# A change to a kernel

A Trainium2 kernel in raw Bass. Each change is traced through the code before it is run; then its result is given, and at the end why.

## The inputs

From the reference program:

~~~python
D_MODEL = 1024
BATCH = 1
SEQ = 1024
DEPTH = 1
MEM_LEN = 256
EPS = 1e-6
NEG = -1e30
MAX_POS_OFFSET = 4096
MLA_HEADS = 4
MLA_NOPE = 64
MLA_ROPE = 32
MLA_V = 64
MLA_Q_RANK = 192
MLA_KV_RANK = 128
MLA_OUT = MLA_HEADS * MLA_V
ROPE_THETA = 10000.0
LRU_WIDTH = 512
LRU_BLOCKS = 8
LRU_BLOCK = LRU_WIDTH // LRU_BLOCKS
CONV_W = 4
LRU_C = 8.0
DIFF_HEADS = 4
DIFF_DK = 32
DIFF_DV = 2 * DIFF_DK
DIFF_QK = DIFF_HEADS * 2 * DIFF_DK
DIFF_OUT = DIFF_HEADS * DIFF_DV
MIX_WIDTH = MLA_OUT + LRU_WIDTH + DIFF_OUT
IN_SPLITS = (
    MLA_Q_RANK,
    MLA_Q_RANK + MLA_KV_RANK,
    MLA_Q_RANK + MLA_KV_RANK + MLA_ROPE,
    MLA_Q_RANK + MLA_KV_RANK + MLA_ROPE + LRU_WIDTH,
    MLA_Q_RANK + MLA_KV_RANK + MLA_ROPE + 2 * LRU_WIDTH,
    MLA_Q_RANK + MLA_KV_RANK + MLA_ROPE + 2 * LRU_WIDTH + DIFF_QK,
    MLA_Q_RANK + MLA_KV_RANK + MLA_ROPE + 2 * LRU_WIDTH + 2 * DIFF_QK,
)
N_BUCKETS = 32
MAX_DIST = 128
CROSS_HEADS = 4
CROSS_DH = D_MODEL // CROSS_HEADS
~~~

The reference program's inputs, by name, type and shape:

~~~text
x: float32 [1, 1024, 1024]
mem: float32 [1, 256, 1024]
positions: int32 [1, 1024]
rel_bias: float32 [32, 4]
norm_mix: float32 [1, 1024]
w_in: float32 [1, 1024, 2144]
mla_q_norm: float32 [1, 192]
mla_w_uq: float32 [1, 192, 384]
mla_kv_norm: float32 [1, 128]
mla_w_ukv: float32 [1, 128, 512]
lru_conv_w: float32 [1, 4, 512]
lru_conv_b: float32 [1, 512]
lru_w_a: float32 [1, 8, 64, 64]
lru_b_a: float32 [1, 8, 64]
lru_w_x: float32 [1, 8, 64, 64]
lru_b_x: float32 [1, 8, 64]
lru_lambda: float32 [1, 512]
diff_lambda: float32 [1, 4, 32]
diff_norm: float32 [1, 64]
out_norm_mla: float32 [1, 256]
out_norm_lru: float32 [1, 512]
w_out: float32 [1, 1024, 1024]
norm_cross: float32 [1, 1024]
norm_mem: float32 [1, 1024]
w_cq: float32 [1, 1024, 1024]
w_ckv: float32 [1, 1024, 2048]
w_co: float32 [1, 1024, 1024]
norm_ffn: float32 [1, 1024]
peer_w_q: float32 [1, 1024, 1024]
peer_keys: float32 [1, 2, 128, 64]
peer_u: float32 [1, 16384, 1024]
peer_v: float32 [1, 16384, 1024]
norm_final: float32 [1024]
~~~

## The kernel

This version passes the check below. Parts that the changes do not touch are left out, as marked.

~~~python
import math
from contextlib import ExitStack
import concourse.bass as bass
import numpy as np
from concourse import mybir
F32 = mybir.dt.float32
I32 = mybir.dt.int32
U32 = mybir.dt.uint32
ALU = mybir.AluOpType
ACT = mybir.ActivationFunctionType
AX_X = mybir.AxisListType.X
P = 128
D = 1024
KT = D // P
SEQ = 1024
NB = SEQ // P
MEM = 256
MT = MEM // P
EPS = 1e-6
NEG = -1e30
MLA_H, NOPE, ROPE, MLA_V = 4, 64, 32, 64
Q_RANK, KV_RANK = 192, 128
MLA_SCALE = 1.0 / math.sqrt(NOPE + ROPE)
ROPE_THETA = 10000.0
LRU_W, LRU_G, CONV_W = 512, 64, 4
LT = LRU_W // P
DIFF_H, DK, DV = 4, 32, 64
# ... lines 28 to 32 left out
HEADS, NKEYS, TOPK = 8, 128, 16
EXPERTS = HEADS * TOPK
HALF = 512
# ... lines 36 to 40 left out
MEM_SLICES = 4 * KT
# ... lines 42 to 47 left out
COL, N_COLS = {}, 0
# ... lines 49 to 221 left out
GATE_LAG = 1
DIAG_LAG = STEP + 2
SUM_LAG = STEP + 5
# ... lines 225 to 229 left out
NEAR = 4
# ... lines 231 to 234 left out
def program(nc, x, wstream, columns, w_uq, w_ukv, w_gates, keys_t, ffn_gain, final_gain, mem, positions, pos_cols,
            rel_bias, diff_lambda, peer_u, peer_v, out):
    with ExitStack() as ctx:
        def sb(name, shape, dt=F32):
            return ctx.enter_context(nc.sbuf_tensor(name, shape, dt))
        def pb(name, cols):
            return ctx.enter_context(nc.psum_tensor(name, [P, cols], F32))
# ... lines 242 to 246 left out
        ident = sb("ident", [P, P])
        ones = sb("ones", [P, P])
# ... lines 249 to 251 left out
        wukv = sb("wukv", [P, 2, MLA_H * NOPE])
        wgate = sb("wgate", [P, 2, LT, P])
        keys = sb("keys", [P, 2 * NKEYS])
        mem_k = sb("mem_k", [P, KT, MEM])
        mem_v = sb("mem_v", [P, MT, D])
        k_mla = sb("k_mla", [NOPE + ROPE, MLA_H, SEQ])
        v_mla = sb("v_mla", [P, NB, MLA_H * MLA_V])
        k_diff = sb("k_diff", [P, 2, SEQ])
# ... lines 260 to 266 stand in the diff
        e1 = sb("e1", [P, D])
        pT = sb("pT", [P, KT, P])
        bias_t = sb("bias_t", [P, 2, SEQ])
# ... lines 270 to 286 left out
        dots = sb("dots", [P, EXPERTS])
# ... lines 288 to 294 left out
        latent_n = feat_a[:, 3 * P:6 * P].rearrange("p (a t) -> p a t", a=3)
# ... lines 296 to 300 left out
        lru_x = e0[:, 0:512].rearrange("p (a t) -> p a t", a=LT)
        lru_a = e0[:, 512:1024].rearrange("p (a t) -> p a t", a=LT)
        lru_t = e1[:, 0:512].rearrange("p (a t) -> p a t", a=LT)
# ... lines 304 to 315 left out
        near = SEQ - P
        curve = [rows[:, 2 * h:2 * h + 2, :].rearrange("p a c -> p (a c)") for h in range(DIFF_H + 1)]
        ahead = rows[:, 13, :]
        away_i, away, by_away = rows[:, 13, 0:1], rows[:, 13, 1:2], rows[:, 13, 2:2 + DIFF_H]
        limits, reached = rows[:, 13, 64:65 + BUCKETS], rows[:, 13, 128:129 + BUCKETS]
# ... lines 321 to 332 stand in the diff
        packed = nc.dram_tensor("packed", (BLOCK_SLICES // 2, P, 2 * HALF), F32, kind="Internal").ap()
        rope_d = nc.dram_tensor("rope_rows", (2, ROPE, SEQ), F32, kind="Internal").ap()
        cols_in, rows_in, pos_in, mem_in = sem("cols_in"), sem("rows_in"), sem("pos_in"), sem("mem_in")
# ... lines 336 to 342 left out
        dve_step, act_step, pool_step = sem("dve_step"), sem("act_step"), sem("pool_step")
        prep_step, out_step, any_step, top_step = (sem(n) for n in ("prep_step", "out_step", "any_step", "top_step"))
        cleared = sem("cleared")
        pre = {n: sem("pre_" + n) for n in
               ("square", "xs", "turned", "memT", "k_out", "v_out", "abs", "exp", "lamsum",
                "lamexp", "rope_arg", "rope_done", "rope_stored", "band", "stored", "flag", "steps", "limits", "on_diag", "curve_ps",
                "curve", "blank", "decays", "spread")}
# ... lines 350 to 353 left out
        proj_out = [sem(f"proj_out{g}") for g in range(5)]
        lat_sq, lat_sum, lat_n = sem("lat_sq"), sem("lat_sum"), sem("lat_n")
        up_q, up_k, up_v, q_swap, q_nope, q_rope, k_rope, kv_out = (sem(n) for n in (
# ... lines 357 to 361 left out
        p_turned, pT_made, pv_ps = sem("p_turned"), sem("pT_made"), sem("pv_ps")
# ... lines 363 to 365 left out
        c_ps, c_max, c_exp, c_norm, c_turned, c_pT, co_ps, co_out = (sem(n) for n in (
# ... lines 367 to 373 left out
        u_used, v_used = sem("u_used"), sem("v_used")
# ... lines 375 to 377 left out
        class Steps:
# ... lines 379 to 382 left out
            def note(self, ins):
                ins.then_inc(self.sem, 1)
                self.n += 1
            def settle(self, eng):
                eng.wait_ge(self.sem, self.origin + self.n)
            def run(self, eng, ins):
                self.note(ins)
                self.settle(eng)
# ... lines 391 to 394 left out
        def bc(ap, shape):
            return ap.broadcast_to(shape)
# ... lines 397 to 425 left out
            def run(self, front, b):
                for name, self.first, self.last in spans():
                    if name in front:
                        if self.bp is not None:
                            self.ahead = iter(self.stops[self.body][name])
                        self.part(0)
                        front[name](b)
                self.to(FRONT_END)
# ... lines 434 to 444 left out
        def ends_block(bp, p, at):
            return p == at and not (isinstance(bp, int) and bp == 0)
# ... lines 447 to 455 stand in the diff
        block = ctx.enter_context(nc.Block())
        @block.sync
        def _(sp):
            def load_pair(i, n):
                ge(sp, w_used, n - 2 * W_RING + 2)
                dst = w_ring[:, slot_of(n), :]
                if n < MEM_SLICES + BLOCK_SLICES:
                    dst, src = dst.rearrange("p (s c) -> p s c", s=2), wstream[i:i + 2].rearrange("s p c -> p s c")
                else:
                    src = packed[(i - MEM_SLICES) // 2]
                sp.dma_start(dst, src).then_inc(w_landed[slot_of(n)], 16)
            def pack(first, last):
                for i in range(first, last):
                    src = wstream[MEM_SLICES + 2 * i:MEM_SLICES + 2 * i + 2].rearrange("s p c -> p s c")
# ... lines 470 to 477 left out
            for t in range(MT):
                sp.dma_start(mem_x[t][:, :], mem[t * P:(t + 1) * P, :]).then_inc(mem_in, 16)
# ... lines 480 to 482 left out
            sp.dma_start(wuq[0:Q_RANK - P, 1, :], w_uq[0:Q_RANK - P, 1, :]).then_inc(consts_in, 16)
            sp.dma_start(wukv[:, :, :], w_ukv).then_inc(consts_in, 16)
            sp.dma_start(wgate[:, :, :, :], w_gates).then_inc(consts_in, 16)
# ... lines 486 to 496 left out
            def store_curves():
                sp.wait_ge(pre["blank"], DIFF_H + 2)
                sp.wait_ge(pre["curve"], DIFF_H)
                for h in range(DIFF_H, -1, -1):
                    sp.dma_start(slanted[h, :, 0:CURVE], curve[h]).then_inc(pre["stored"], 16)
            def store_rows():
# ... lines 503 to 508 left out
                with sp.Else():
                    for reg, value in ((row_at, P), (col_at, 0), (row_step, P), (col_step, 0)):
                        sp.reg_mov(reg, value)
                    with sp.Fori(0, NB) as b:
                        for h in range(DIFF_H + 1):
                            sp.wait_ge(ones_made, 1)
                            sp.wait_ge(pre["band"], b * (DIFF_H + 1) + (h + 1))
                            sp.dma_start(bias_rows[h, bass.ds(b * P + P, P), 0:SEQ], rows[:, h, :]).then_inc(pre["stored"], 16)
# ... lines 517 to 522 left out
            def load_bias(b, h):
                turn = (h + 1) % (DIFF_H + 1)
                at, left = sp.snap(row_at, min_val=0, max_val=SEQ), sp.snap(col_at, min_val=0, max_val=SEQ)
# ... lines 526 to 536 left out
            def load_x(b):
                sp.wait_ge(ones_made, 1)
                ge(sp, bias_used, b * (DIFF_H + 1) - 1)
                sp.dma_start(x_in[:, :], x[bass.ds(b * P, P), :]).then_inc(x_landed, 16)
            def load_rope(b):
# ... lines 542 to 544 left out
                sp.dma_start(rope_t[NOPE:NOPE + ROPE, :, :],
                             rope_d[:, :, bass.ds(b * P, P)].rearrange("c r t -> r c t")).then_inc(rope_landed, 16)
# ... lines 547 to 589 left out
            def load_gain(b):
                sp.wait_ge(ones_made, 1)
                sp.wait_ge(handed, b + 1)
                sp.dma_start(xs[:, :], final_gain.partition_broadcast(P)).then_inc(gain_landed, 16)
# ... lines 594 to 612 left out
        def _(pool):
            pool.memset(ident[:, :], 0.0).then_inc(pool_step, 1)
# ... lines 615 to 628 left out
            pool.memset(curve[DIFF_H][:, 0:SEQ], 0.0).then_inc(pre["blank"], 1)
            for h in range(DIFF_H, -1, -1):
                pool.memset(curve[h][:, SEQ:CURVE], NEG).then_inc(pre["blank"], 1)
            waited = dict.fromkeys((u_used, v_used, v_added, ids_handed, v_ids_handed), 0)
# ... lines 633 to 635 left out
            def gather_u(j):
                wait_next(u_used)
                pool.indirect_dma_start(u_rows[:, j % G_RING, :], None, peer_u,
                                        bass.IndirectOffsetOnAxis(ap=ids_u[:, j:j + 1], axis=0)).then_inc(u_landed[j % G_RING], 16)
            def gather_v(j):
# ... lines 641 to 645 left out
                pool.indirect_dma_start(v_rows[:, j % G_RING, :], None, peer_v,
                                        bass.IndirectOffsetOnAxis(ap=ids[:, j:j + 1], axis=0)).then_inc(v_landed[j % G_RING], 16)
# ... lines 648 to 661 left out
            def bias_of(add, wait, dist, mask, dst, heads):
# ... lines 663 to 677 left out
            with pool.Else():
# ... lines 679 to 692 left out
                pool.wait_ge(pre["steps"], 1)
                pool.wait_ge(pre["curve_ps"], 1)
                pool.iota(ahead.bitcast(I32), [[1, SEQ]], base=0, channel_multiplier=-1).then_inc(ahead_made, 1)
# ... lines 696 to 726 left out
        def _(pe):
            def slice_of(n):
                if n % 2 == 0:
                    pe.wait_ge(w_landed[slot_of(n)], 16 * landings(n))
                return w_ring[:, slot_of(n), n % 2 * HALF:(n % 2 + 1) * HALF]
            def mem_slice(i):
                return slice_of(IN_SLICES + i)
            def block_slice(b, i):
                return slice_of(place(b, i))
# ... lines 736 to 742 stand in the diff
                    pe.wait_ge(pre["xs"], t + 1)
                    for k in range(KT):
                        ins = pe.transpose((ps_sum, ps_s)[t][:, k * P:(k + 1) * P], mem_x[t][:, k * P:(k + 1) * P], ident[:, :])
                    ins.then_inc(pre["turned"], 1)
            def mem_piece(i):
                if i == 0:
                    pe.wait_ge(pre["memT"], 2 * MT)
                if i < 2 * KT:
                    f, half = i // 2, i % 2
# ... lines 752 to 754 left out
                    at = (f // 2) % 2 * HALF + (f % 2) * MEM
# ... lines 756 to 766 left out
                ins.then_inc(w_used, 1)
            def opening(p):
                for i in pieces(p):
# ... lines 770 to 776 stand in the diff
                pe.wait_ge(scaled, b + 1)
                for g in range(2):
                    turn_half(feat_a, g)
# ... lines 780 to 782 left out
            def col_tile(b, i, dst, lhs=hT, second=None):
                for half in range(2):
                    if half and second is not None:
                        pe.wait_ge(hT_made, second)
# ... lines 787 to 791 left out
            def project(b, g, first, n):
                for i in range(n):
# ... lines 794 to 796 left out
                    if i == 0 and g >= 2:
                        pe.wait_ge(proj_out[g - 2], b + 1)
                    dst = ps_p[g % 2][:, i * P:(i + 1) * P]
                    if g < 4:
                        col_tile(b, first + i, dst)
                    else:
                        for half in range(2):
                            w = block_slice(b, 2 * (first + i) + half).rearrange("p (k c) -> p k c", k=4)
                            for k in range(4):
                                kt = 4 * half + k
                                ins = pe.matmul(dst, hT[:, kt, :], w[:, k, :], start=(kt == 0), stop=(kt == KT - 1))
                            ins.then_inc(w_used, 1)
# ... lines 809 to 817 stand in the diff
                for h in range(MLA_H):
                    dst = ps_p[1][:, h * P:(h + 1) * P]
                    pe.matmul(dst, wuq[:, 0, h * P:(h + 1) * P], latent_n[:, 0, :], start=True, stop=False)
                    ins = pe.matmul(dst, wuq[0:64, 1, h * P:(h + 1) * P], latent_n[0:64, 1, :], start=False, stop=True)
                ins.then_inc(up_q, 1)
                pe.wait_ge(proj_out[4], b + 1)
                for h in range(MLA_H):
# ... lines 825 to 849 stand in the diff
                return [(c, min(c + 512, n)) for c in range(0, n, 512)]
            def scores(b, n):
                ge(pe, s_max, 12 * b + n)
                for c0, c1 in key_spans(b):
                    if n < MLA_H:
                        ins = pe.matmul(ps_s[:, c0:c1], q_mla[0:NOPE + ROPE, n, :], k_mla[:, n, c0:c1], start=True, stop=True)
                    else:
                        half = n - MLA_H
# ... lines 858 to 861 left out
            def values(b, m, bank, v, h):
                pe.wait_ge(pT_made, 16 * b + (2 * m + 2))
                for t in range(key_tiles(b)):
                    ins = pe.matmul(bank[:, h * DV:(h + 1) * DV], pT[:, t, :], v[:, t, h * DV:(h + 1) * DV],
                                    start=(t == 0), stop=(t == key_tiles(b) - 1))
                ins.then_inc(pv_ps, 1)
            def mla(b, h):
                if h == 0:
                    pe.wait_ge(q_nope, b + 1)
                    pe.wait_ge(q_rope, b + 1)
                    pe.wait_ge(k_rope, b + 1)
                    pe.wait_ge(kv_out, 2 * b + 2)
                    scores(b, 0)
                scores(b, h + 1)
                pace.part(0.4)
# ... lines 877 to 885 stand in the diff
                if h < DIFF_H - 1:
# ... lines 887 to 902 stand in the diff
                    for kt in range(KT):
                        if kt % 4 == 0:
# ... lines 905 to 910 left out
                        pe.matmul(ps_s[:, n * 512:(n + 1) * 512], lhs[:, kt, :], w, start=(kt == 0), stop=(kt == KT - 1)).then_inc(w_used, 1)
# ... lines 912 to 924 left out
            def cross_scores(b):
                pe.wait_ge(q_out, 4 * b + 2)
                pe.wait_ge(out_added, 4 * b + 2)
                for h in range(CROSS_H):
                    for j in range(2):
                        ins = pe.matmul(ps_s[:, h * MEM:(h + 1) * MEM], feat_q[:, 2 * h + j, :], mem_k[:, 2 * h + j, :],
                                        start=(j == 0), stop=(j == 1))
                ins.then_inc(c_ps, 1)
            def cross_mix(b):
                pace.part(0.3)
# ... lines 935 to 941 stand in the diff
                for f in range(KT):
                    for m in range(MT):
                        ins = pe.matmul(ps_p[f // 4][:, (f % 4) * P:(f % 4 + 1) * P], mem_v[:, m, f * P:(f + 1) * P],
                                        pT[:, 2 * (f // 2) + m, :], start=(m == 0), stop=(m == MT - 1))
# ... lines 946 to 991 left out
            def second_project():
                project(0, 1, 3, 4)
# ... lines 994 to 1000 stand in the diff
                mla(0, 0)
            pace = Pace(add_row, opening, TENSOR_STOPS)
# ... lines 1003 to 1011 left out
        def _(act):
            def copy(dst, src, scale=1.0):
                return act.activation(dst, src, ACT.Copy, scale=scale)
            def square_x(b, n):
# ... lines 1016 to 1019 left out
                act.activation((xs if n else e1)[:, :], (x_next if n else x_in)[:, :], ACT.Square, accum_out=small[:, n:n + 1]).then_inc(squared, 1)
            def square_mem():
                for t in range(MT):
                    act.wait_ge(mem_in, 16 * MT)
                    if t:
                        act.wait_ge(pre["square"], t)
                    act.activation(pT[:, :, :].rearrange("p a b -> p (a b)"), mem_x[t][:, :], ACT.Square,
                                   accum_out=small[:, 122 + t:123 + t]).then_inc(pre["square"], 1)
# ... lines 1028 to 1035 stand in the diff
                act.wait_ge(pre["lamsum"], 1)
                act.activation(lam_t[:, 2:4], lam_t[:, 0:2], ACT.Exp).then_inc(pre["lamexp"], 1)
            def spread_angles():
                act.wait_ge(cols_in, 16)
                at, own = slice(COL["freq"], COL["freq"] + 2), slice(NOPE, NOPE + ROPE)
                for a in (0, 1, 3):
                    copy(cols[a * ROPE:(a + 1) * ROPE, at], cols[own, at]).then_inc(pre["spread"], 1)
# ... lines 1043 to 1051 left out
            def opening(p):
                for i in pieces(p - 1):
# ... lines 1054 to 1059 left out
                    elif i in (3 * KT, 4 * KT):
                        n = i // KT - 3
                        act.wait_ge(w_used, IN_SLICES + 2 * KT + KT * (n + 1))
                        for t in range(MT):
                            copy(mem_v[:, t, n * 512:(n + 1) * 512], ps_sum[:, t * 512:(t + 1) * 512]).then_inc(pre["v_out"], 1)
            def project_0(b):
# ... lines 1066 to 1068 left out
                copy(k_swap[NOPE:NOPE + ROPE, :], ps_p[0][96:128, P:2 * P]).then_inc(proj_out[0], 1)
            def project_1(b):
# ... lines 1071 to 1073 left out
                copy(k_diff[:, :, bass.ds(b * P, P)], ps_p[1][:, 2 * P:4 * P].rearrange("p (a t) -> p a t", a=2)).then_inc(proj_out[1], 1)
            def project_2(b):
                pace.part(1)
                act.wait_ge(w_used, products(b, 22))
                copy(conv_in[:, :, CONV_W - 1:], ps_p[0][:, :].rearrange("p (a t) -> p a t", a=LT)).then_inc(proj_out[2], 1)
            def project_3(b):
# ... lines 1080 to 1082 left out
                act.activation(gelu_g.rearrange("p a t -> p (a t)"), ps_p[1][:, :], ACT.Gelu).then_inc(proj_out[3], 1)
            def project_4(b):
                pace.part(1)
                act.wait_ge(w_used, products(b, 34))
                copy(v_diff[:, bass.ds(b, 1), :].rearrange("p a c -> p (a c)"), ps_p[0][:, 0:2 * P]).then_inc(proj_out[4], 1)
            def mla_up(b):
                act.wait_ge(up_q, b + 1)
                copy(e1[NOPE:NOPE + ROPE, 0:512], ps_p[1][96:128, :]).then_inc(q_swap, 1)
                copy(q_mla[0:NOPE, :, :].rearrange("p a t -> p (a t)"), ps_p[1][0:NOPE, :], MLA_SCALE).then_inc(q_nope, 1)
# ... lines 1092 to 1105 stand in the diff
                for i in range(LT):
                    act.activation(lru_a[:, i, :], lru_t[:, i, :], ACT.Exp, bias=lru_c[:, i:i + 1], scale=lru_c[:, i:i + 1])
                for i in range(LT):
                    ins = act.activation(lru_t[:, i, :], lru_t[:, i, :], ACT.Tanh, bias=lru_c[:, LT + i:LT + i + 1],
# ... lines 1110 to 1113 left out
                act.activation(lru_t.rearrange("p a t -> p (a t)"), lru_t.rearrange("p a t -> p (a t)"), ACT.Sqrt).then_inc(root_out, 1)
            def exp_scores(b, n, buf):
                act.wait_ge(s_max, 12 * b + n + 1)
                keys_n = key_tiles(b) * P
# ... lines 1118 to 1126 stand in the diff
                pace.part(0.4)
                out_pT(b, h)
            def diff(b, h):
                exp_scores(b, 4 + 2 * h, e0)
# ... lines 1131 to 1134 left out
            def queries(b, n):
                for g in range(2):
                    pace.part((g + 1) / 2)
                    act.wait_ge(w_used, products(b, (50, 82)[n] + 8 * (g + 1)))
                    copy(feat_a[:, g * 512:(g + 1) * 512], ps_p[g][:, :], CROSS_SCALE if n == 0 else 1.0).then_inc(q_out, 1)
            def cross_scores(b):
                act.wait_ge(c_max, b + 1)
                for h in range(CROSS_H):
                    ins = act.activation(e0[:, h * MEM:(h + 1) * MEM], ps_s[:, h * MEM:(h + 1) * MEM], ACT.Exp,
                                         bias=small[:, 64 + h:65 + h], scale=small[:, 5:6], accum_out=small[:, 68 + h:69 + h])
                ins.then_inc(c_exp, 1)
            def cross_mix(b):
# ... lines 1147 to 1153 stand in the diff
                    copy(feat_b[:, g * 512:(g + 1) * 512], ps_p[g][:, :]).then_inc(co_out, 1)
            def peer_scores(b):
                act.wait_ge(rooted, b + 1)
                for g in range(2):
                    act.wait_ge(k_ps, 2 * b + g + 1)
                    copy((e0, e1)[g][:, :], ps_s[:, :], small[:, 105:106]).then_inc(k_out, 1)
# ... lines 1160 to 1175 left out
            def position(bp, p):
                if p % STEP == STEP - 1 and p < EXPERTS:
                    s = p // STEP
                    act.wait_ge(u_used, bp * EXPERTS + (G_RING + (s + 1) * STEP))
                    act.activation(acts[:, s * STEP:(s + 1) * STEP], dots[:, s * STEP:(s + 1) * STEP], ACT.Gelu).then_inc(acts_made, 1)
# ... lines 1181 to 1185 left out
                if j is not None and not on_vector(j):
# ... lines 1187 to 1190 left out
                    act.activation(diag[:, n % 4, :], ident[:, :], ACT.Copy, scale=coef[:, j:j + 1]).then_inc(diag_made, 1)
# ... lines 1192 to 1195 left out
            def store_out(bp):
                act.wait_ge(ones_made, 1)
                act.wait_ge(fin_made, bp + 1)
                act.dma_start(out[bass.ds(bp * P, P), :], x_cur[:, :]).then_inc(fin_stored, 16)
# ... lines 1200 to 1225 left out
        def _(dve):
            steps = Steps(dve_step)
            scores_waited, keys_waited, top_waited = (counter(dve, n) for n in ("scores_waited", "keys_waited", "top_waited"))
            def run(ins):
                steps.run(dve, ins)
# ... lines 1231 to 1251 left out
            def first_columns():
                dve.memset(ones[:, :], 1.0).then_inc(ones_made, 1)
# ... lines 1254 to 1256 left out
                dve.tensor_tensor(lam4, col("lam", 0, LT), neg4, ALU.max).then_inc(pre["abs"], 1)
                dve.wait_ge(pre["abs"], 1)
            def buckets():
# ... lines 1260 to 1270 left out
                for h in range(DIFF_H):
                    dve.tensor_scalar(on_diag[:, h, :], ident[:, :], by_away[:, h:h + 1], None, ALU.mult).then_inc(pre["on_diag"], 1)
            def scale_mem():
                for t in range(MT):
# ... lines 1275 to 1277 left out
                    dve.tensor_scalar(mem_x[t][:, :], mem_x[t][:, :], small[:, 125:126], None, ALU.mult).then_inc(pre["xs"], 1)
                    dve.wait_ge(pre["xs"], t + 1)
            def gain_mem():
                for t in range(MT):
                    dve.wait_ge(pre["turned"], t + 1)
                    for g in range(2):
                        dve.tensor_tensor(mem_t[:, 4 * g:4 * g + 4, t * P:(t + 1) * P],
                                          (ps_sum, ps_s)[t][:, g * 512:(g + 1) * 512].rearrange("p (a t) -> p a t", a=4),
                                          bc(col("mem", 4 * g, 4).unsqueeze(2), [P, 4, P]), ALU.mult).then_inc(pre["memT"], 1)
# ... lines 1287 to 1313 left out
            def lambdas():
# ... lines 1315 to 1320 left out
                dve.tensor_tensor(steps_t[:, :], table[:, DIFF_H:], table[:, 0:(BUCKETS - 1) * DIFF_H], ALU.subtract)\
                   .then_inc(pre["steps"], 1)
# ... lines 1323 to 1357 left out
            def next_norm(b):
                scale_x(b)
                pace.part(0.7)
                for g in range(2):
# ... lines 1362 to 1368 stand in the diff
                gain_x(b, n, 1)
                root_x(b, n, (5, 105)[n - 1])
                if n == 2:
                    dve.nop().then_inc(rooted, 1)
            def latents(b):
                dve.wait_ge(proj_out[0], b + 1)
# ... lines 1375 to 1382 stand in the diff
                dve.scalar_tensor_tensor(latent_n[0:64, 1, :], latent[0:64, 1, :], col("qn", 1)[0:64, :], pT[0:64, 5, :],
                                         ALU.mult, ALU.mult)
                dve.scalar_tensor_tensor(latent_n[:, 2, :], latent[:, 2, :], col("kvn"), pT[:, 6, :], ALU.mult, ALU.mult)\
                   .then_inc(lat_n, 1)
            def mla_up(b):
# ... lines 1388 to 1391 left out
                dve.tensor_tensor(k_mla[rr, :, bass.ds(b * P, P)], bc(pT[rr, 3:4, :], [ROPE, MLA_H, P]),
                                  bc(pT[rr, 4:5, :], [ROPE, MLA_H, P]), ALU.add).then_inc(k_rope, 1)
# ... lines 1394 to 1401 left out
                dve.tensor_tensor(q_mla[rr, :, :], straight, swapped, ALU.add).then_inc(q_rope, 1)
            def conv(b):
                dve.wait_ge(proj_out[2], b + 1)
# ... lines 1405 to 1413 left out
            def gates(b):
# ... lines 1415 to 1420 left out
                dve.scalar_tensor_tensor(lru_t, lru_x, 1.0, lru_t, ALU.add, ALU.mult).then_inc(root_in, 1)
# ... lines 1422 to 1428 left out
                steps.note(dve.tensor_copy(h_last[:, :], lru_x[:, :, P - 1]))
                dve.wait_ge(proj_out[3], b + 1)
                run(dve.tensor_tensor(lru_i, lru_x, gelu_g, ALU.mult))
                dve.tensor_tensor(lru_t, lru_i, lru_i, ALU.mult).then_inc(lru_sq, 1)
# ... lines 1433 to 1439 stand in the diff
                ins.then_inc(lru_done, 1)
                dve.wait_ge(lru_done, b + 1)
# ... lines 1442 to 1456 left out
            def diff(b, h):
# ... lines 1458 to 1472 left out
                dve.scalar_tensor_tensor(e0[:, 0:keys_n], e1[:, 0:keys_n], small[:, 74:75], e0[:, 0:keys_n], ALU.mult, ALU.add)\
                   .then_inc(w_done, 1)
            def join(b):
                dve.wait_ge(pv_ps, 8 * b + 8)
# ... lines 1477 to 1485 stand in the diff
                steps.note(dve.tensor_tensor_reduce(xs[:, 256:512], xs[:, 0:256], xs[:, 0:256], 1.0, 0.0, ALU.mult, ALU.add,
                                                    small[:, 84:85]))
                run(dve.tensor_tensor(xs[:, 768:1024], xs[:, 512:768], xs[:, 512:768], ALU.mult))
                run(dve.tensor_reduce(small[:, 85:89], xs[:, 768:1024].rearrange("p (h c) -> p h c", h=DIFF_H), AX_X, ALU.add))
                steps.note(dve.tensor_scalar(small[:, 90:91], small[:, 84:85], 1.0 / (MLA_H * MLA_V), EPS, ALU.mult, ALU.add))
                run(dve.tensor_scalar(small[:, 91:95], small[:, 85:89], 1.0 / DV, EPS, ALU.mult, ALU.add))
                rsqrt(small[:, 95:100], small[:, 90:95], small[:, 100:105])
                dve.tensor_scalar(xs[:, 0:256], xs[:, 0:256], small[:, 95:96], None, ALU.mult)
                o = xs[:, 512:768].rearrange("p (h c) -> p h c", h=DIFF_H)
# ... lines 1495 to 1501 stand in the diff
            def add_out(b, first, norm):
                for n in range(2):
# ... lines 1504 to 1508 left out
                    dve.tensor_tensor(x_next[:, n * 512:(n + 1) * 512], x_next[:, n * 512:(n + 1) * 512],
                                      ps_s[:, n * 512:(n + 1) * 512], ALU.add).then_inc(out_added, 1)
# ... lines 1511 to 1537 left out
            def top(b, g):
                pace.part(0.2)
                wait_more(dve, k_out, keys_waited, 1)
                at = range(8 * g, 8 * g + 8)
                top16([top_v[:, a, :] for a in at], [top_i[:, a, :] for a in at],
                      [(e0, e1)[g][:, k * NKEYS:(k + 1) * NKEYS] for k in range(8)], 0.2, 1.0)
            def choose(b, g):
# ... lines 1545 to 1552 left out
                for i0, i1, n in ((0, NEAR, TOPK), (NEAR, TOPK, NEAR)):
                    at, shape = NEAR * i0 * (TOPK // NEAR), [P, 4, i1 - i0, n]
# ... lines 1555 to 1561 left out
                if g:
                    dve.tensor_tensor(g3, best_v[:, :, :], bc(best_v[:, :, 0:1], [P, HEADS, TOPK]), ALU.subtract).then_inc(g_arg, 1)
# ... lines 1564 to 1595 left out
            def hand_ids(b):
                if isinstance(b, int) and b == 0:
                    dve.wait_ge(consts_in, 96)
                dve.wait_ge(u_used, b * EXPERTS + G_RING)
# ... lines 1600 to 1608 left out
            def hand_x(b):
                ge(dve, fin_stored, 16 * b)
                dve.tensor_copy(x_cur[:, :], x_next[:, :]).then_inc(x_handed, 1)
# ... lines 1612 to 1620 left out
            for h in range(4):
                front[f"mla_{h}"] = lambda b, h=h: mla(b, h)
                front[f"diff_{h}"] = lambda b, h=h: diff(b, h)
# ... lines 1624 to 1630 stand in the diff
                if ends_block(bp, p, SUM_AT):
                    sum_out(bp - 1)
                    hand_last_ids(bp)
# ... lines 1634 to 1639 left out
                at, j = row_of(bp, p, SUM_LAG)
                if j is not None and on_vector(j):
                    dve.wait_ge(v_landed[j % G_RING], at * (16 * EXPERTS // G_RING) + 16 * (j // G_RING + 1))
                    dve.wait_ge(v_added, at * (EXPERTS // SHARE) + (j + G_RING) // SHARE)
                    dve.wait_ge(coef_made, at * STEPS + (j // STEP + 1))
                    dve.scalar_tensor_tensor(x_cur[:, :], v_rows[:, j % G_RING, :], coef[:, j:j + 1], x_cur[:, :], ALU.mult, ALU.add)\
                       .then_inc(v_added, 1)
                at, last = row_of(bp, p, GATE_LAG + 1)
                if last is not None and last % STEP == STEP - 1:
                    s = last // STEP
                    dve.wait_ge(acts_made, at * STEPS + s + 1)
                    if s == 0:
                        dve.wait_ge(g_handed, at + 1)
# ... lines 1653 to 1656 left out
            def sum_out(bp):
                dve.wait_ge(v_used, bp * SUM_ROWS + (SUM_ROWS + SUM_SLOTS))
                dve.wait_ge(v_added, bp * (EXPERTS // SHARE) + (EXPERTS + G_RING) // SHARE)
                dve.tensor_tensor(x_cur[:, :], x_cur[:, :], ps_sum[:, :], ALU.add).then_inc(fin_sum, 1)
# ... lines 1661 to 1668 left out
            dve.nop().then_inc(u_used, G_RING)
# ... lines 1670 to 1700 left out
def kernel(x, mem, positions, rel_bias, norm_mix, w_in, mla_q_norm, mla_w_uq, mla_kv_norm, mla_w_ukv, lru_conv_w, lru_conv_b,
# ... lines 1702 to 1714 left out
    at = np.cumsum([0, Q_RANK, KV_RANK, ROPE, LRU_W, LRU_W, 256, 256, 256])
# ... lines 1716 to 1751 left out
    ins = {
        "x": A(x)[0], "wstream": wstream, "columns": columns, "w_uq": w_uq, "w_ukv": w_ukv, "w_gates": w_gates, "keys_t": keys_t,
        "ffn_gain": A(norm_ffn)[0], "final_gain": A(norm_final), "mem": A(mem)[0], "positions": A(positions)[0],
        "pos_cols": A(positions)[0].reshape(NB, P).T,
        "rel_bias": A(rel_bias).reshape(-1), "diff_lambda": A(diff_lambda)[0].reshape(-1), "peer_u": A(peer_u)[0],
        "peer_v": A(peer_v)[0],
    }
    ins = {k: np.ascontiguousarray(v) for k, v in ins.items()}
# ... lines 1760 to 1765 left out
~~~

## The check

Each version is built for the chip and then run in the instruction-level simulator with its race detector on. The run must end, and the outputs must be finite and agree with the reference within bounds. A version can fail by a data race, a semaphore race, a deadlock, NaN or inf, wrong values, a read of memory that it has not written, or a refusal by the build. The simulator fills memory that was never written with NaN and refuses most reads of bytes that still belong to an earlier tile.

## Change 1, to the kernel above

~~~diff
--- before.py
+++ after.py
@@ -260,7 +260,6 @@
         v_diff = sb("v_diff", [P, NB, DIFF_H * DV])
         x_next = sb("x_next", [P, D])
         x_cur = sb("x_cur", [P, D])
-        h_cur = sb("h_cur", [P, D])
         xs = sb("xs", [P, D])
         hT = sb("hT", [P, KT, P])
         e0 = sb("e0", [P, D])
@@ -321,12 +320,14 @@
         counted = rows[:, 13, 5 + DIFF_H:6 + DIFF_H + BUCKETS // 2]
         inside, picked = rows[:, 13, 192:192 + BUCKETS], rows[:, 13, 256:256 + BUCKETS * DIFF_H]
         on_diag = rows[:, 13, 512:1024].rearrange("p (h c) -> p h c", h=DIFF_H)
-        mem_x = (x_cur, h_cur)
+        mem_x = (x_cur, xs)
         angle, turns, cosines, sines = (rows[:, 10, i * 256:(i + 1) * 256] for i in range(4))
         ps_sum = pb("ps_sum", D)
         ps_p = [pb("ps_p0", 512), pb("ps_p1", 512)]
         ps_s = pb("ps_s", D)
-        ps_t = [pb("ps_t0", 512), pb("ps_t1", 512)]
+        h_cur = pb("h_cur", D)
+        ps_lat, ps_up = ps_s[:, 0:2 * P], ps_s[:, HALF:HALF + MLA_H * MLA_V]
+        mla_o, diff_o = ps_p[0][:, 0:256], ps_p[0][:, 256:512]
         bias_d = nc.dram_tensor("bias_rows", (DIFF_H + 1, (SEQ + P) * PITCH), F32, kind="Internal").ap()
         bias_rows = bias_d.rearrange("h (r c) -> h r c", c=PITCH)
         slanted = bias_d[:, 1:1 + P * (PITCH + 1)].rearrange("h (p c) -> h p c", c=PITCH + 1)
@@ -447,9 +448,10 @@
         wide = [NB]
         def key_tiles(b):
             return 2 if isinstance(b, int) and b == 0 else wide[0]
-        def tile_halves(b):
+        def turn_groups(b):
             n = key_tiles(b)
-            return [(0, (n + 1) // 2), ((n + 1) // 2, n)]
+            half = (n + 1) // 2 if n <= 4 else 4
+            return [(0, half, ps_p[1][:, :]), (half, n, ps_s[:, HALF:] if n <= 4 else ps_p[1][:, :])]
         def wait_more(eng, semaphore, waited, n):
             eng.wait_ge(semaphore, eng.snap(waited) + n)
             eng.reg_add(waited, waited, n)
@@ -736,7 +738,7 @@
             def curves():
                 pe.wait_ge(pre["on_diag"], DIFF_H)
                 for h in range(DIFF_H):
-                    ins = pe.matmul(ps_t[1][:, h * P:(h + 1) * P], ones[:, :], on_diag[:, h, :], start=True, stop=True)
+                    ins = pe.matmul(h_cur[:, h * P:(h + 1) * P], ones[:, :], on_diag[:, h, :], start=True, stop=True)
                 ins.then_inc(pre["curve_ps"], 1)
             def turn_mem():
                 for t in range(MT):
@@ -770,7 +772,7 @@
                     mem_piece(i)
             def turn_half(src, g):
                 for k in range(4):
-                    ins = pe.transpose(ps_t[g][:, k * P:(k + 1) * P], src[:, (4 * g + k) * P:(4 * g + k + 1) * P], ident[:, :])
+                    ins = pe.transpose(ps_p[g][:, k * P:(k + 1) * P], src[:, (4 * g + k) * P:(4 * g + k + 1) * P], ident[:, :])
                 ins.then_inc(turned, 1)
             def turn_scaled(b):
                 pace.part(0.6)
@@ -809,9 +811,9 @@
             def latents(b):
                 pe.wait_ge(lat_sq, b + 1)
                 sq = pT
-                pe.matmul(ps_t[0][:, 0:P], ones[:, :], sq[:, 0, :], start=True, stop=False)
-                pe.matmul(ps_t[0][:, 0:P], ones[0:64, :], sq[0:64, 1, :], start=False, stop=True)
-                pe.matmul(ps_t[0][:, P:2 * P], ones[:, :], sq[:, 2, :], start=True, stop=True).then_inc(lat_sum, 1)
+                pe.matmul(ps_lat[:, 0:P], ones[:, :], sq[:, 0, :], start=True, stop=False)
+                pe.matmul(ps_lat[:, 0:P], ones[0:64, :], sq[0:64, 1, :], start=False, stop=True)
+                pe.matmul(ps_lat[:, P:2 * P], ones[:, :], sq[:, 2, :], start=True, stop=True).then_inc(lat_sum, 1)
             def mla_up(b):
                 pe.wait_ge(lat_n, b + 1)
                 pe.wait_ge(proj_out[3], b + 1)
@@ -825,25 +827,28 @@
                     ins = pe.matmul(ps_p[0][0:NOPE, h * P:(h + 1) * P], wukv[:, 0, h * NOPE:(h + 1) * NOPE], latent_n[:, 2, :],
                                     start=True, stop=True)
                 ins.then_inc(up_k, 1)
-                pe.matmul(ps_t[1][:, 0:MLA_H * MLA_V], latent_n[:, 2, :], wukv[:, 1, :], start=True, stop=True).then_inc(up_v, 1)
+                pe.matmul(ps_up, latent_n[:, 2, :], wukv[:, 1, :], start=True, stop=True).then_inc(up_v, 1)
             def gates(b):
                 pace.part(0.1)
                 pe.wait_ge(conv_done, b + 1)
                 pe.wait_ge(kv_out, 2 * b + 2)
+                pe.wait_ge(q_rope, b + 1)
                 for a in range(2):
                     for i in range(LT):
-                        ins = pe.matmul(ps_t[a][:, i * P:(i + 1) * P], wgate[:, a, i, :], lru_x[:, i, :], start=True, stop=True)
+                        ins = pe.matmul(ps_p[a][:, i * P:(i + 1) * P], wgate[:, a, i, :], lru_x[:, i, :], start=True, stop=True)
                     ins.then_inc(gate_ps, 1)
             def recur(b):
                 pace.part(0.5)
                 pe.wait_ge(lru_sq, b + 1)
                 for i in range(LT):
-                    ins = pe.matmul(ps_t[0][:, 0:P], ones[:, :], lru_t[:, i, :], start=(i == 0), stop=(i == LT - 1))
+                    ins = pe.matmul(ps_p[0][:, 0:P], ones[:, :], lru_t[:, i, :], start=(i == 0), stop=(i == LT - 1))
                 ins.then_inc(lru_sum, 1)
-            def turn_p(b, src):
-                for g, (t0, t1) in enumerate(tile_halves(b)):
+            def turn_p(b, m, src):
+                for g, (t0, t1, bank) in enumerate(turn_groups(b)):
+                    if g and key_tiles(b) > 4:
+                        pe.wait_ge(pT_made, 16 * b + (2 * m + 1))
                     for t in range(t0, t1):
-                        ins = pe.transpose(ps_t[g][:, (t - t0) * P:(t - t0 + 1) * P], src[:, t * P:(t + 1) * P], ident[:, :])
+                        ins = pe.transpose(bank[:, (t - t0) * P:(t - t0 + 1) * P], src[:, t * P:(t + 1) * P], ident[:, :])
                     ins.then_inc(p_turned, 1)
             def key_spans(b):
                 n = key_tiles(b) * P
@@ -877,9 +882,9 @@
                 if h == 0:
                     pe.wait_ge(lru_done, b + 1)
                 pe.wait_ge(s_exp, 12 * b + h + 1)
-                turn_p(b, (e0, e1)[h % 2])
+                turn_p(b, h, (e0, e1)[h % 2])
                 pace.part(0.8)
-                values(b, h, ps_p[0], v_mla, h)
+                values(b, h, mla_o, v_mla, h)
             def diff(b, h):
                 scores(b, 5 + 2 * h)
                 pace.part(0.3)
@@ -887,16 +892,16 @@
                     scores(b, 6 + 2 * h)
                 pace.part(0.6)
                 pe.wait_ge(w_done, 4 * b + h + 1)
-                turn_p(b, e0)
+                turn_p(b, MLA_H + h, e0)
                 pace.part(0.85)
-                values(b, MLA_H + h, ps_p[1], v_diff, h)
+                values(b, MLA_H + h, diff_o, v_diff, h)
             def join(b):
                 pace.part(0.9)
                 pe.wait_ge(y_made, b + 1)
                 for k in range(2):
-                    pe.transpose(ps_t[0][:, k * P:(k + 1) * P], xs[:, k * P:(k + 1) * P], ident[:, :])
+                    pe.transpose(ps_p[1][:, k * P:(k + 1) * P], xs[:, k * P:(k + 1) * P], ident[:, :])
                 for k in range(2):
-                    ins = pe.transpose(ps_t[0][:, (2 + k) * P:(3 + k) * P], xs[:, 512 + k * P:512 + (k + 1) * P], ident[:, :])
+                    ins = pe.transpose(ps_p[1][:, (2 + k) * P:(3 + k) * P], xs[:, 512 + k * P:512 + (k + 1) * P], ident[:, :])
                 ins.then_inc(y_turned, 1)
             def row_product(b, first, lhs, norm, made, count):
                 for n in range(2):
@@ -935,7 +940,7 @@
                 pe.wait_ge(c_norm, b + 1)
                 for g in range(2):
                     for k in range(4):
-                        ins = pe.transpose(ps_t[g][:, k * P:(k + 1) * P], e0[:, (4 * g + k) * P:(4 * g + k + 1) * P], ident[:, :])
+                        ins = pe.transpose(ps_p[g][:, k * P:(k + 1) * P], e0[:, (4 * g + k) * P:(4 * g + k + 1) * P], ident[:, :])
                     ins.then_inc(c_turned, 1)
                 pace.part(0.6)
                 pe.wait_ge(c_pT, 2 * b + 2)
@@ -994,7 +999,6 @@
                 turn_mem()
             def first_up():
                 pe.wait_ge(consts_in, 96)
-                pe.wait_ge(pre["curve"], DIFF_H)
                 mla_up(0)
             def first_mla():
                 pe.wait_ge(cleared, 6)
@@ -1028,8 +1032,8 @@
             def out_curves():
                 act.wait_ge(pre["curve_ps"], 1)
                 for h in range(DIFF_H):
-                    copy(curve[h][:, 0:near], bc(ps_t[1][:, h * P:h * P + 1], [P, near]))
-                    copy(curve[h][:, near:SEQ], ps_t[1][:, h * P:(h + 1) * P]).then_inc(pre["curve"], 1)
+                    copy(curve[h][:, 0:near], bc(h_cur[:, h * P:h * P + 1], [P, near]))
+                    copy(curve[h][:, near:SEQ], h_cur[:, h * P:(h + 1) * P]).then_inc(pre["curve"], 1)
             def early_exps():
                 act.wait_ge(pre["abs"], 1)
                 act.activation(small[:, 12:12 + LT], small[:, 8:8 + LT], ACT.Exp, scale=-1.0).then_inc(pre["exp"], 1)
@@ -1092,14 +1096,14 @@
                 act.wait_ge(up_k, b + 1)
                 copy(k_mla[0:NOPE, :, bass.ds(b * P, P)], ps_p[0][0:NOPE, :].rearrange("p (a t) -> p a t", a=MLA_H)).then_inc(kv_out, 1)
                 act.wait_ge(up_v, b + 1)
-                copy(v_mla[:, bass.ds(b, 1), :].rearrange("p a c -> p (a c)"), ps_t[1][:, 0:MLA_H * MLA_V]).then_inc(kv_out, 1)
+                copy(v_mla[:, bass.ds(b, 1), :].rearrange("p a c -> p (a c)"), ps_up).then_inc(kv_out, 1)
             def gates(b):
                 pace.part(0.1)
                 act.wait_ge(q_rope, b + 1)
                 for a, dst in ((0, lru_t), (1, lru_i)):
                     act.wait_ge(gate_ps, 2 * b + a + 1)
                     for i in range(LT):
-                        ins = act.activation(dst[:, i, :], ps_t[a][:, i * P:(i + 1) * P], ACT.Tanh,
+                        ins = act.activation(dst[:, i, :], ps_p[a][:, i * P:(i + 1) * P], ACT.Tanh,
                                              bias=gates_c[:, a * LT + i:a * LT + i + 1], scale=0.5)
                     ins.then_inc(gate_out, 1)
                 act.wait_ge(gate_out, 2 * b + 2)
@@ -1118,9 +1122,9 @@
                 act.activation(buf[:, 0:keys_n], buf[:, 0:keys_n], ACT.Exp, bias=small[:, 32 + n:33 + n],
                                accum_out=small[:, 48 + n:49 + n]).then_inc(s_exp, 1)
             def out_pT(b, m):
-                for g, (t0, t1) in enumerate(tile_halves(b)):
+                for g, (t0, t1, bank) in enumerate(turn_groups(b)):
                     act.wait_ge(p_turned, 16 * b + (2 * m + g + 1))
-                    copy(pT[:, t0:t1, :].rearrange("p a t -> p (a t)"), ps_t[g][:, 0:(t1 - t0) * P]).then_inc(pT_made, 1)
+                    copy(pT[:, t0:t1, :].rearrange("p a t -> p (a t)"), bank[:, 0:(t1 - t0) * P]).then_inc(pT_made, 1)
             def mla(b, h):
                 for n in ((0, 1), (2,), (3,), ())[h]:
                     exp_scores(b, n, (e0, e1)[n % 2])
@@ -1147,7 +1151,7 @@
                 pace.part(0.6)
                 for g in range(2):
                     act.wait_ge(c_turned, 2 * b + g + 1)
-                    copy(pT[:, 4 * g:4 * g + 4, :].rearrange("p a t -> p (a t)"), ps_t[g][:, :]).then_inc(c_pT, 1)
+                    copy(pT[:, 4 * g:4 * g + 4, :].rearrange("p a t -> p (a t)"), ps_p[g][:, :]).then_inc(c_pT, 1)
                 pace.part(1)
                 for g in range(2):
                     act.wait_ge(co_ps, 2 * b + g + 1)
@@ -1362,7 +1366,7 @@
                     gain_x(b, 0, g)
             def gain_x(b, n, g):
                 dve.wait_ge(turned, 6 * b + 2 * n + g + 1)
-                dve.tensor_tensor((hT, pT, hT)[n][:, 4 * g:4 * g + 4, :], ps_t[g][:, :].rearrange("p (a t) -> p a t", a=4),
+                dve.tensor_tensor((hT, pT, hT)[n][:, 4 * g:4 * g + 4, :], ps_p[g][:, :].rearrange("p (a t) -> p a t", a=4),
                                   bc(col(("mix", "cross", "ffn")[n], 4 * g, 4).unsqueeze(2), [P, 4, P]), ALU.mult).then_inc(hT_made, 1)
             def norm(b, n):
                 pace.part(0.3)
@@ -1375,8 +1379,8 @@
                 dve.tensor_tensor(pT[:, 0:3, :], latent, latent, ALU.mult).then_inc(lat_sq, 1)
                 pace.part(0.7)
                 dve.wait_ge(lat_sum, b + 1)
-                steps.note(dve.tensor_scalar(pT[:, 3, :], ps_t[0][:, 0:P], 1.0 / Q_RANK, EPS, ALU.mult, ALU.add))
-                run(dve.tensor_scalar(pT[:, 4, :], ps_t[0][:, P:2 * P], 1.0 / KV_RANK, EPS, ALU.mult, ALU.add))
+                steps.note(dve.tensor_scalar(pT[:, 3, :], ps_lat[:, 0:P], 1.0 / Q_RANK, EPS, ALU.mult, ALU.add))
+                run(dve.tensor_scalar(pT[:, 4, :], ps_lat[:, P:2 * P], 1.0 / KV_RANK, EPS, ALU.mult, ALU.add))
                 flat = pT[:, :, :].rearrange("p a t -> p (a t)")
                 rsqrt(flat[:, 5 * P:7 * P], flat[:, 3 * P:5 * P], flat[:, 0:2 * P])
                 dve.scalar_tensor_tensor(latent_n[:, 0, :], latent[:, 0, :], col("qn", 0), pT[:, 5, :], ALU.mult, ALU.mult)
@@ -1433,7 +1437,7 @@
             def recur(b):
                 pace.part(0.8)
                 dve.wait_ge(lru_sum, b + 1)
-                run(dve.tensor_scalar(lru_a[:, 0, :], ps_t[0][:, 0:P], 1.0 / LRU_W, EPS, ALU.mult, ALU.add))
+                run(dve.tensor_scalar(lru_a[:, 0, :], ps_p[0][:, 0:P], 1.0 / LRU_W, EPS, ALU.mult, ALU.add))
                 rsqrt(lru_a[:, 1, :], lru_a[:, 0, :], lru_a[:, 2, :])
                 for i in range(LT):
                     ins = dve.scalar_tensor_tensor(hT[:, 2 + i, :], lru_i[:, i, :], col("yn", 2 + i), lru_a[:, 1, :], ALU.mult, ALU.mult)
@@ -1477,9 +1481,9 @@
                 firsts = small[:, 52:60].rearrange("p (h c) -> p h c", c=2)
                 steps.note(dve.reciprocal(small[:, 76:80], small[:, 48:52]))
                 run(dve.reciprocal(small[:, 122:126], firsts[:, :, 0]))
-                for n, bank, at in ((0, ps_p[0], 76), (512, ps_p[1], 122)):
+                for n, bank, at in ((0, mla_o, 76), (512, diff_o, 122)):
                     ins = dve.tensor_tensor(xs[:, n:n + 256].rearrange("p (h c) -> p h c", c=DV),
-                                            bank[:, 0:256].rearrange("p (h c) -> p h c", c=DV),
+                                            bank.rearrange("p (h c) -> p h c", c=DV),
                                             bc(small[:, at:at + 4].unsqueeze(2), [P, DIFF_H, DV]), ALU.mult)
                     steps.note(ins)
                 steps.settle(dve)
@@ -1495,7 +1499,7 @@
                 dve.tensor_tensor(o, o, bc(small[:, 96:100].unsqueeze(2), [P, DIFF_H, DV]), ALU.mult).then_inc(y_made, 1)
                 pace.part(0.9)
                 dve.wait_ge(y_turned, b + 1)
-                t = ps_t[0][:, :].rearrange("p (a t) -> p a t", a=4)
+                t = ps_p[1][:, :].rearrange("p (a t) -> p a t", a=4)
                 dve.tensor_tensor(hT[:, 0:2, :], t[:, 0:2, :], bc(col("yn", 0, 2).unsqueeze(2), [P, 2, P]), ALU.mult)
                 dve.scalar_tensor_tensor(hT[:, 6:8, :], t[:, 2:4, :], 1.0 - LAM_INIT, bc(col("yn", 6, 2).unsqueeze(2), [P, 2, P]),
                                          ALU.mult, ALU.mult).then_inc(yT_made, 1)
@@ -1624,7 +1628,7 @@
             def multiply_row(bp, p):
                 dve.wait_ge(u_landed[p % G_RING], bp * (16 * EXPERTS // G_RING) + 16 * (p // G_RING + 1))
                 row = u_rows[:, p % G_RING, :]
-                dve.tensor_tensor_reduce(row, row, h_cur[:, :], 1.0, 0.0, ALU.mult, ALU.add, dots[:, p:p + 1]).then_inc(u_used, 1)
+                dve.tensor_tensor_reduce(row, h_cur[:, :], row, 1.0, 0.0, ALU.mult, ALU.add, dots[:, p:p + 1]).then_inc(u_used, 1)
             def position(bp, p):
                 if p < EXPERTS:
                     multiply_row(bp, p)
~~~

### Trace

1. Hunks in order, without judgement.
 - `h_cur` leaves SBUF, and `mem_x` becomes `(x_cur, xs)`. `ps_t` goes, `h_cur = pb("h_cur", D)` comes. `ps_lat` and `ps_up` are views of `ps_s`; `mla_o` and `diff_o` are views of `ps_p[0]`.
 - `turn_groups` replaces `tile_halves`.
 - PE: `curves` writes `h_cur`; `turn_half` writes `ps_p[g]`; `latents` writes `ps_lat`; up_v writes `ps_up`; `gates` writes `ps_p[a]` with a new wait on `q_rope`; `recur` writes `ps_p[0]`; `turn_p` takes `m` and a wait on `pT_made`; `values` goes to `mla_o`/`diff_o`; `join` writes `ps_p[1]`; `cross_mix` writes `ps_p[g]`; `first_up` loses `pre["curve"]`.
 - ACT and DVE readers follow those moves. `multiply_row` swaps its inputs.

2. PSUM space: `ps_sum` 2 banks, `ps_p` 1+1, `ps_s` 2, `h_cur` 2, which is 8 of 8. Each 512-column view (`ps_s[:, HALF:]`, `ps_p[1]`) lies in one bank. `ps_lat` (0:256) is in bank 0 of `ps_s`; `ps_up` (512:768) is in bank 1. SBUF shrinks by 4 KiB.

3. Is `h_cur` legal in PSUM? `curves` writes four 128-column products into its first bank, ACT reads them, and `multiply_row` reads `h_cur` as its only PSUM input with `row` from SBUF. The Trainium skill's PSUM page allows VectorE one tensor input from PSUM and fp32 writes. `h_cur` is F32. The line that fills `h_cur` for the experts is left out; the unchanged `load_gain` waits on `handed` before overwriting `xs`, consistent with a DVE handover reading SBUF. No printed DMA or Pool instruction names `h_cur`.

4. Can the block 0 handover overwrite curves still being read by ACT? ACT does `out_curves` in the prologue and later serves `exp_scores`, `q_out` and `k_out`. ACT is strict FIFO by the PSUM page, and DVE's `top` waits on `k_out` before the choices that feed the handover. The removed `pre["curve"]` wait guarded up_v's overwrite of `ps_t[1]`; up_v now lands in `ps_up`, so that hazard is gone. `store_curves` keeps its own wait.

5. `mem_x[1] = xs`: the DMA fills it, ACT squares it, DVE scales it, and PE transposes it after `pre["xs"]`. `gain_mem` waits for `pre["turned"]` on DVE. Would block 0 touch `xs` sooner? `square_x(b, 0)` writes `e1`, and `turn_scaled` reads `feat_a`. The printed users of `xs` are `square_x` with n=1, `join` and the gain load, all late in the block. Left-out prologue lines cannot be settled here.

6. `turn_half` in `ps_p[g]`, n=0: the last reader of both banks is ACT's second `queries`, which writes `feat_a`. Block b+1 scales into `feat_a`, which peer products still read, so that scaling must follow `q_out`. Afterwards `project(b, 0)` overwrites `ps_p[0]`, needing hT, hence both `gain_x` halves finished, so `project(b, 1)` finds `ps_p[1]` free. The exact first wait is in left-out lines, but hT data itself requires it.

7. `turn_half` for n=1 and n=2: before n=1 the banks held the attention outputs and `y`. DVE reads both in `join` before `yT_made`, which the output product consumes. Before n=2 they held the cross result, copied into `feat_b` under `co_out`, which the row product consumes. Both normalisations' transposes come after those products have begun.

8. `latents` in `ps_s`: for b>0 the last reader is ACT's `k_out` copy. PE waits `lat_sq`, DVE waited `proj_out[0] >= b+1`, and ACT issued that after `k_out`. For b=0, `gain_mem` on DVE reads `ps_s` before `lat_sq`, and `mem_piece(0)` waits `memT >= 4`. The two sums use separate columns, and the first group (start, then stop) is finished before the second start clears the bank's bits, so no partial sum is lost.

9. `ps_up` is read by ACT into `v_mla`, making `kv_out = 2b+2`. `mla` with h=0 waits for exactly `2 * b + 2` before `scores(b, 0)`. DVE's `ps_lat` reads precede `lat_n`. Both halves of `ps_s` are therefore free for scores.

10. `gates`: `ps_p[0]` held up_k, released at `kv_out`; `ps_p[1]` held up_q, read by ACT (`q_swap`, `q_nope`, both before `kv_out` on ACT) and possibly by DVE for `straight`. The added `pe.wait_ge(q_rope, b + 1)` covers DVE. Can this wait lock up? DVE raises `q_rope` in `mla_up`, depending on up_q and `q_swap`, not on gates. `recur` overwrites `ps_p[0]` after `lru_sq`, downstream of ACT's gate activations through `root_out`.

11. `turn_groups`: n=2 gives (0,1) in `ps_p[1]` and (1,2) in `ps_s[:, 512:]`; n=4 gives (0,2),(2,4). Scores then span at most columns 0:512 of `ps_s`, so group 1's bank is not theirs. n=6 gives (0,4),(4,6); n=8 gives (0,4),(4,8), both in `ps_p[1]`.

12. Large case, b=4, m=0: PE raises `p_turned` to 65, then waits `pT_made >= 65`. ACT waits 65, copies, makes 65. PE writes group 1 and raises 66; ACT makes 66; `values` waits 66. m=7: waits 79, then 80, agreeing with 16 per block. Is ACT able to reach that copy? In `mla(b, 0)` it does exps 0 and 1, whose scores PE issued before `turn_p`; in `diff` PE issues scores 5+2h first, and 6+2h too if h < DIFF_H - 1. No cycle.

13. Next `turn_p` reuses `ps_p[1]` only after `values` saw the full `pT_made`. The first one waits `lru_done`, after ACT's reading of gate 1 and DVE's `ps_p[0]` read in `recur`.

14. `mla_o` and `diff_o` share `ps_p[0]`. Each head's group runs start to stop in PE order before another begins. By the PSUM page a start clears bits, not data, so finished columns survive. Nothing else writes that bank until DVE reads at `pv_ps >= 8b+8`. `bank.rearrange` sees 256 columns = 4×64. The `y` transposes use `ps_p[1]` after `y_made`.

15. `cross_mix`: `ps_p` was last read for `q_out`, waited as `4 * b + 2` in `cross_scores`. The mix products overwrite it after `c_pT >= 2b+2`.

16. Weighing: every moved bank has a release on each traced path. The riskiest new access is group 1 of `turn_p` reusing `ps_p[1]`, closed by `pe.wait_ge(pT_made, 16 * b + (2 * m + 1))`. Remaining doubt lies in left-out users of `xs` and the left-out writer of `h_cur`. The forecast is a pass.

Verdict before the run: it passes the check (chance of passing: 84 in 100).

### Result

The version passed the check. It also gave the right result on a Trainium2 chip.

## Why change 1 passed

A near version failed with a data race:

~~~text
PsumBankConflict: PSUM bank conflict (core 0): PE WRITE(ps_p0) and the earlier DVE READ(ps_p0) both use PSUM bank 2, partitions 0-31, and nothing orders them: the earlier instruction is DVE instruction #91 and engine PE is only synchronized with DVE instructions through #89.
Prior Instruction I-22857 : DVE TensorScalarPtr out=[dt.float32@pT_set+512:[[1024, 128], [1, 128]]] in=[dt.float32@ps_p0_set+384:[[512, 128], [1, 128]], 0.0078125, 0.000001] op0=AluOpType.mult reverse0=False op1=AluOpType.add reverse1=False apply_transpose=False is_tensor_scalar_addr=False is_scalar_tensor_tensor=False is_tensor_tensor_scan=False negate_second_output=False  update:S[dve_step]++1
[cut]
~~~

From that version to this one:

~~~diff
--- before.py
+++ after.py
@@ -327,5 +327,5 @@
         ps_s = pb("ps_s", D)
         h_cur = pb("h_cur", D)
-        ps_lat, ps_up = ps_p[0][:, 2 * P:4 * P], ps_s[:, 0:MLA_H * MLA_V]
+        ps_lat, ps_up = ps_s[:, 0:2 * P], ps_s[:, HALF:HALF + MLA_H * MLA_V]
         mla_o, diff_o = ps_p[0][:, 0:256], ps_p[0][:, 256:512]
         bias_d = nc.dram_tensor("bias_rows", (DIFF_H + 1, (SEQ + P) * PITCH), F32, kind="Internal").ap()
@@ -452,6 +452,5 @@
             n = key_tiles(b)
             half = (n + 1) // 2 if n <= 4 else 4
-            second = ps_p[1][:, 256:] if n <= 4 else ps_s[:, 6 * P:] if n <= 6 else ps_p[1][:, :]
-            return [(0, half, ps_p[1][:, :]), (half, n, second)]
+            return [(0, half, ps_p[1][:, :]), (half, n, ps_s[:, HALF:] if n <= 4 else ps_p[1][:, :])]
         def wait_more(eng, semaphore, waited, n):
             eng.wait_ge(semaphore, eng.snap(waited) + n)
@@ -812,5 +811,4 @@
             def latents(b):
                 pe.wait_ge(lat_sq, b + 1)
-                pe.wait_ge(proj_out[2], b + 1)
                 sq = pT
                 pe.matmul(ps_lat[:, 0:P], ones[:, :], sq[:, 0, :], start=True, stop=False)
@@ -848,5 +846,5 @@
             def turn_p(b, m, src):
                 for g, (t0, t1, bank) in enumerate(turn_groups(b)):
-                    if g and key_tiles(b) > 6:
+                    if g and key_tiles(b) > 4:
                         pe.wait_ge(pT_made, 16 * b + (2 * m + 1))
                     for t in range(t0, t1):
~~~

The easiest place to break is the bank that holds the latent sums. The near version put `ps_lat` at `ps_p[0][:, 2 * P:4 * P]`. Its message names a DVE read at `ps_p0_set+384` with factor 0.0078125, which is 1/128: the `ps_lat[:, P:2 * P]` read scaled by `1.0 / KV_RANK`. It is DVE #91, and PE is synchronized only through #89.

The PE writer is cut from the message. Likely it is `project` with g = 4, which writes `ps_p[4 % 2]`, that is `ps_p[0]`, after `pe.wait_ge(proj_out[g - 2], b + 1)`. That wait is on ACT's copy, not on DVE's read. The near version's `pe.wait_ge(proj_out[2], b + 1)` in `latents` protected only the write of the sums, not their later reading.

Here `ps_lat, ps_up = ps_s[:, 0:2 * P], ps_s[:, HALF:HALF + MLA_H * MLA_V]` takes the sums out of the projection banks. `ps_up` is in the other bank of `ps_s` and is written after `pe.wait_ge(lat_n, b + 1)`. `scores(b, 0)` writes the sums' bank only after that and after `kv_out`; `lat_n` follows DVE's reads.

The rule comes from the message and the Trainium skill's PSUM page: two engines on one bank and quadrant need an order, even at different columns.

The trace in hindsight. The forecast was right. Steps 8 and 9 decided it: they give the release of `ps_s` before the sums and the order from DVE's reads through `lat_n` to the scores. They did not consider why the projection banks would fail.

Step 5 is false in "`square_x` with n=1": the code has `xs if n else e1`, so every nonzero n writes `xs`, and `(5, 105)[n - 1]` shows norms 1 and 2.

Steps 3, 5 and 6 rested partly on left-out lines: the writer of `h_cur`, the prologue users of `xs`, and the first wait of `project` (the wait of `turn_scaled`, on `scaled`, is printed). The pass in the simulator settles those doubts for the checker; the chip run gave the right result.

To carry over. When a temporary PSUM result moves into a bank that another pipeline reuses, look past the wait before its write and find what orders its last reader before the bank's next writer. A wait on a different engine's copy does not cover that reader unless the copy is itself ordered after the reader.
